# A change to a kernel

A Trainium2 kernel in Tile for eight cores. Each change is traced through the code before it is run; then its result is given, and at the end why.

## The inputs

From the reference program:

~~~python
D_MODEL = 1024
BATCH = 1
SEQ = 256
DEPTH = 1
DEC_BATCH = 1
DEC_SEQ = 2048
PAST_LEN = 512
GRID_W = 64
N_HEADS_GLA = 4
HEAD_DK = 128
HEAD_DV = 256
GLA_KDIM = N_HEADS_GLA * HEAD_DK
GLA_VDIM = N_HEADS_GLA * HEAD_DV
GATE_RANK = 16
GATE_NORM = 16.0
CHUNK = 64
N_FGROUPS = 4
FGROUP_CH = 128
FOURIER_DIM = N_FGROUPS * FGROUP_CH
ROPE_BASE = 10000.0
EPS = 1e-6
IN_DIM = 2 * GLA_KDIM + 2 * GLA_VDIM + 2 * GATE_RANK + 2 * FOURIER_DIM + 2 * D_MODEL
kernel_name = "hybrid_gla_fnet_diffusion_step"
_drawn_inputs = setup_float32
def setup_float32(seed: int = 0) -> dict:
    key = jax.random.key(0)
    ks = jax.random.split(key, 24)
    f32 = jnp.float32
    nrm = lambda k, shape, s: jax.random.normal(k, shape, f32) * s
    st_shape = (DEC_BATCH, DEPTH, N_HEADS_GLA, HEAD_DK, HEAD_DV)
    return {
        "x_prompt": nrm(ks[0], (BATCH, SEQ, D_MODEL), 1.0),
        "x_sample": nrm(ks[1], (DEC_BATCH, DEC_SEQ, D_MODEL), 1.0),
        "state_gla_fwd": nrm(ks[2], st_shape, 1.0),
        "state_gla_bwd": nrm(ks[3], st_shape, 1.0),
        "c": nrm(ks[4], (DEC_BATCH, D_MODEL), 1.0),
        "c_ctx": nrm(ks[5], (D_MODEL,), 1.0),
        "w_ada": nrm(ks[6], (DEPTH, D_MODEL, 3 * D_MODEL), 0.5 * D_MODEL ** -0.5),
        "b_ada": nrm(ks[7], (DEPTH, 3 * D_MODEL), 0.02),
        "norm_g": 1.0 + nrm(ks[8], (DEPTH, D_MODEL), 0.02),
        "w_in": nrm(ks[9], (DEPTH, D_MODEL, IN_DIM), D_MODEL ** -0.5),
        "w_alpha_fwd": nrm(ks[10], (DEPTH, GATE_RANK, GLA_KDIM), GATE_RANK ** -0.5),
        "b_alpha_fwd": nrm(ks[11], (DEPTH, GLA_KDIM), 0.02),
        "w_alpha_bwd": nrm(ks[12], (DEPTH, GATE_RANK, GLA_KDIM), GATE_RANK ** -0.5),
        "b_alpha_bwd": nrm(ks[13], (DEPTH, GLA_KDIM), 0.02),
        "gla_norm_g": 1.0 + nrm(ks[14], (DEPTH, HEAD_DV), 0.02),
        "w_four": nrm(ks[15], (DEPTH, N_FGROUPS, FGROUP_CH, FGROUP_CH), FGROUP_CH ** -0.5),
        "w_proj_a": nrm(ks[16], (DEPTH, GLA_VDIM, D_MODEL), GLA_VDIM ** -0.5),
        "w_proj_b": nrm(ks[17], (DEPTH, FOURIER_DIM, D_MODEL), FOURIER_DIM ** -0.5),
        "w_out": nrm(ks[18], (DEPTH, D_MODEL, D_MODEL), D_MODEL ** -0.5),
        "final_norm_g": 1.0 + nrm(ks[19], (D_MODEL,), 0.02),
    }
def setup_float32(seed=0):
    import zlib
    import numpy as np
    out = dict(_drawn_inputs(seed))
    spreads = {}
    factors = {'state_gla_fwd': 8.0,
     'state_gla_bwd': 8.0,
     'b_alpha_fwd': 5.591,
     'b_alpha_bwd': 5.597,
     'gla_norm_g': 8.0,
     'final_norm_g': 2.835}
    for name, (base, spread) in spreads.items():
        noise = np.random.default_rng([zlib.crc32(name.encode()), seed]).standard_normal(out[name].shape)
        drawn = base * np.exp(spread * noise) if base else spread * noise
        out[name] = __import__('jax').numpy.asarray(drawn.astype(out[name].dtype))
    for name, factor in factors.items():
        out[name] = (out[name] * factor).astype(out[name].dtype)
    return out
def setup_inputs():
    return {k: jnp.asarray(v).astype(jnp.bfloat16) for k, v in setup_float32(0).items()}
~~~

## The kernel

This version passes the check below. Parts that the changes do not touch are left out, as marked.

~~~python
import math
import ml_dtypes
import numpy as np
from concourse import bass, mybir
from concourse.libnrt import (
    PhysicalAddress,
    get_dma_mask_from_physical,
    logical_to_physical_core_id,
)
F32 = mybir.dt.float32
BF = mybir.dt.bfloat16
U16 = mybir.dt.uint16
ACT = mybir.ActivationFunctionType
ALU = mybir.AluOpType
POOL = mybir.EngineType.Pool
SP = mybir.EngineType.SP
PE = mybir.EngineType.PE
ACTE = mybir.EngineType.Activation
DVE = mybir.EngineType.DVE
EPS = 1e-6
D = 1024
NB = 9
NT = NB * 128
TT = 288
KC = 8
# ... lines 26 to 41 left out
def _bf(a):
    return np.ascontiguousarray(np.asarray(a, dtype=np.float64).astype(ml_dtypes.bfloat16))
# ... lines 44 to 60 left out
def _rope():
    n_freq = 32
    freqs = 10000.0 ** (-np.arange(n_freq) / n_freq)
    t = np.arange(2048)
    ang = np.stack([(t // 64)[:, None] * freqs, (t % 64)[:, None] * freqs], axis=1)
    c, s = np.cos(ang), np.sin(ang)
    cf = np.stack([c, c], axis=2).reshape(2048, 128)
    sf = np.stack([-s, s], axis=2).reshape(2048, 128)
    tab = np.stack([cf, sf], axis=1)
    return _bf(tab.reshape(2, 8, 128, 2, 128).transpose(0, 2, 1, 3, 4))
def _dft(n, half, cols):
    out = []
    for s in range(2):
        k = 2 * np.arange(cols) + s
        t = np.arange(half)
        ph = 2 * np.pi * ((t[:, None] * k[None, :]) % n) / n
        sc = 1.0 / math.sqrt(n * 128)
        out.append(np.stack([np.cos(ph) * sc, -np.sin(ph) * sc], axis=1))
    return np.stack(out)
def _peer(arm, rank):
    logical = arm.logical - arm.logical % 8 + rank
    phys = logical_to_physical_core_id(logical, arm.node_id_4, trn_type="TRN2")
    mask = get_dma_mask_from_physical(int(arm) % 128, phys)
    return PhysicalAddress.from_phys(phys, node_id=arm.node_id_4), mask
def _pair_masks(arm, me):
    out, used = {}, 0
    for dst in sorted(range(8), key=lambda r: (r // 4 == me // 4, r)):
        pa, m = _peer(arm, dst)
        e = [i for i in range(16) if (m & ~used) >> i & 1][:2]
        mk = sum(1 << i for i in e)
        used |= mk
        out[dst] = (pa, mk)
    return out
EVEN, ODD = [0, 2, 4, 6], [1, 3, 5, 7]
def kernel(tc, ins, outs):
# ... lines 96 to 118 left out
    with (
        tc.tile_pool(name="cst", bufs=1) as P,
        tc.tile_pool(name="big", bufs=5) as BIG,
        tc.tile_pool(name="rot", bufs=2) as R,
        tc.tile_pool(name="dr", bufs=1, space=bass.MemoryType.DRAM) as DR,
        tc.tile_pool(name="ps", bufs=7, space=bass.MemoryType.PSUM) as PS,
        tc.tile_pool(name="px", bufs=1, space=bass.MemoryType.PSUM) as PX,
    ):
        def ps(shape, dt=F32):
            return PS.tile(shape, dt, name="ps", tag="ps")
        def big(shape):
            return BIG.tile(shape, BF, name="big", tag="big")
        def ct(shape, dt, name, tag=None):
            return P.tile(shape, dt, name=name, tag=tag or name)
        def k1(shape, dt, name):
            return R.tile(shape, dt, name=name, tag="k1", bufs=8)
        def row(name):
            return R.tile([128, D], BF, name=name, tag="row", bufs=4)
# ... lines 137 to 139 left out
        xgp = ct([128, 4, KC, 32], BF, "xgp")
        up = ct([128, NT], BF, "up")
        rst = ct([128, 2, 256], BF, "rst")
        oA = [ct([128, 4, 2, 160], BF, "oA0"), ct([128, 4, 2, 128], BF, "oA1")]
        fA = ct([128, 4, 2, 128], BF, "fA")
        fAp = ct([128, 4, 2, 16], BF, "fAp")
        yd = DR.tile([8, 128, D], BF, name="yd")
        yw = [DR.tile([8, 64, D], BF, name=f"yw{i}") for i in range(2)]
        yp = DR.tile([8, 32, D], BF, name="yp")
        yst = DR.tile([8, 128, 256], BF, name="yst")
        with tc.collective(
            replica_groups=[list(range(8))],
            shared_outs=[
                allr[:], xg0[:], xg1[:], xgp[:], up[:], rst[:], oA[0][:], oA[1][:], fA[:], fAp[:],
                yd[:], yw[0][:], yw[1][:], yp[:], yst[:],
            ],
            sems=17,
        ) as cc, tc.manual_schedule(engines={PE, POOL, ACTE, DVE, SP}):
            (
                s_ada, s_x0, s_x1, s_xp, s_u, s_st, s_oa, s_ob, s_f, s_fp, s_y0, s_y1, s_y2, s_y3, s_ys, s_adl, s_xl,
            ) = cc.sems
            crow = ct([64, 128], BF, "crow")
            nc.vector.memset(crow[:], 0.0)
            cst = ct([128, 9 * 128 + 5], BF, "cst")
            xt = [ct([128, D], BF, f"xt{i}") for i in range(3)]
            w_ada = ct([128, KC, 384], BF, "w_ada")
            wa_src = ins["w_ada"][0].rearrange("(k p) n -> p k n", p=128)
            w1 = ct([128, KC, 544], BF, "w1")
            wu = ct([128, KC, 128], BF, "wu")
            wz = ct([128, 512], BF, "wz", "fst")
            nc.vector.memset(wz[:], 0.0)
            nc.sync.dma_start(out=crow[0:8, :], in_=ins["c"][0].rearrange("(k p) -> k p", p=128))
            nc.scalar.dma_start(out=crow[8:16, :], in_=ins["c_ctx"].rearrange("(k p) -> k p", p=128))
            nc.scalar.dma_start(out=cst[:, 0:128], in_=consts[:, 0:128])
            nc.sync.dma_start(out=xt[0][:], in_=ins["x_sample"][0, 0:128, :])
            nc.sync.dma_start(out=w_ada[:, 4:8, :], in_=wa_src[:, 4:8, :])
            nc.scalar.dma_start(out=w_ada[:, 0:4, :], in_=wa_src[:, 0:4, :])
# ... lines 177 to 204 left out
            def after(inst, dep):
                tc.add_manual_dep(
                    inst.ins if hasattr(inst, "ins") else inst,
                    (dep.ins if hasattr(dep, "ins") else dep).name,
                    mybir.DependencyInfo(mybir.DependencyClass.Sync, mybir.DependencyReason.DATA),
                    reason="order",
                )
# ... lines 212 to 215 left out
            nc.vector.memset(ln_scl[:], math.log(scl))
            def rsqrt(o, i, scale, np_=128, bias=0.0):
                nc.scalar.activation(o, i, ACT.Ln, bias=epst[0:np_, :], scale=scale)
                nc.scalar.activation(o, o, ACT.Exp, bias=bias, scale=-0.5)
            def warm(n):
                pw_ = ps([128, 512])
                for _ in range(n):
                    nc.tensor.matmul(pw_[:], wz[:, 0:128], wz[:], start=True, stop=True)
# ... lines 224 to 229 left out
            xs_ = [row("xs") for _ in range(3)]
            def xsq(b, np_):
                if b == 1:
                    nc.vector.scalar_tensor_tensor(
                        xs_[b][:], xt[b][:], 1.0, xt[b][:], ALU.mult, ALU.mult, accum_out=ss[:, b : b + 1]
                    )
                else:
                    nc.scalar.activation(
                        xs_[b][0:np_, :], xt[b][0:np_, :], ACT.Square, accum_out=ss[0:np_, b : b + 1]
                    )
            def xscale(b, np_):
                nc.vector.tensor_scalar(xs_[b][0:np_, :], xt[b][0:np_, :], rs[0:np_, b : b + 1], None, ALU.mult)
            def xtr(b, np_):
                pt = ps([128, KC, 128], BF)
                for k in range(KC):
                    nc.tensor.transpose(
                        pt[:, k, 0:np_], xs_[b][0:np_, k * 128 : (k + 1) * 128], ident[0:np_, 0:np_]
                    )
                return pt
            def xevac(b, pt, np_):
                a_ = nc.scalar.copy(xh[b][:, 0:4, :], pt[:, 0:4, 0:np_])
                v_ = nc.vector.tensor_copy(xh[b][:, 4:8, :], pt[:, 4:8, 0:np_])
                return a_, v_
# ... lines 253 to 306 left out
            gr = nc.vector.tensor_tensor(arow[:, 1, :], af[:], arow[:, 0, :], ALU.subtract)
            inc = cc.remote_dma_broadcast_einops(
                allr[:], arow[:], remote_sem=s_ada, repeat="R p h f -> S p R h f", local_sem=s_adl
            )
            cc.wait_inc(s_ada, inc, acquire=[allr[:]])
            xsq(1, 128)
            i_ = nc.sync.dma_start(out=w1[:, :, 0:256], in_=w_in[:, :, bass.ds(grp * 256 + 1024, 256)])
            after(i_, gr)
            nc.sync.dma_start(out=w1[:, :, 288:416], in_=w_in[:, :, bass.ds(grp * 128, 128)])
            w1_last = nc.sync.dma_start(out=w1[:, :, 416:544], in_=w_in[:, :, bass.ds(grp * 128 + 512, 128)])
            nc.sync.dma_start(out=rope[:], in_=rope_t[bass.ds(hs, 1)].rearrange("o p b c f -> p (o b) c f"))
            nc.sync.dma_start(out=wal[0:16, 0:128], in_=ins["w_alpha_fwd"][0])
            nc.sync.dma_start(out=wal[16:32, 128:256], in_=ins["w_alpha_bwd"][0])
            nc.sync.dma_start(out=wal[32:33, 0:128], in_=ins["b_alpha_fwd"][:, :])
            nc.sync.dma_start(out=wal[32:33, 128:256], in_=ins["b_alpha_bwd"][:, :])
            warm(5)
            rsqrt(rs[:, 1:2], ss[:, 1:2], 1.0 / D)
            xsq(2, 32)
            rsqrt(rs[0:32, 2:3], ss[0:32, 2:3], 1.0 / D, 32)
            xscale(1, 128)
            pt1 = xtr(1, 128)
            xscale(2, 32)
            ptp = xtr(2, 32)
            warm(4)
            p = ps([128, 16], BF)
            nc.tensor.transpose(p[:], crow[32:48, :], ident[32:48, 32:48])
            nrm = ct([128, 16], F32, "nrm")
            nc.vector.tensor_copy(nrm[:], p[:])
            pa_ = ps([128, 18, 2])
            for r in range(6):
                for h in range(2):
                    nc.tensor.matmul(
                        pa_[:, 3 * r : 3 * r + 3, :].rearrange("p j c -> p (j c)"), allr[:, r, h, :],
                        ident[0:6, 0:6], start=h == 0, stop=h == 1,
                    )
            sh = ct([128, KC, 2], F32, "sh")
            sca = ct([128, KC, 2], F32, "sca")
            nc.vector.scalar_tensor_tensor(
                sca[:], pa_[:, 8:16, :], 1.0,
                nrm[:, 0:8].rearrange("p (k o) -> p k o", o=1).broadcast_to([128, KC, 2]),
                ALU.add, ALU.mult,
            )
            nc.vector.tensor_copy(sh[:], pa_[:, 0:8, :])
            hT = ct([128, KC, NT], BF, "hT")
            hTt = ct([128, KC, TT], BF, "hTt")
            def aff(eng, o, i, k, cnd):
                return eng.tensor_scalar(
                    o, i, sca[:, k, cnd : cnd + 1], sh[:, k, cnd : cnd + 1], ALU.mult, ALU.add
                )
            cc.wait_inc(s_x0, 16, acquire=[xg0[:]])
            for k in range(KC):
                o_ = hT[:, k, 0:1024].rearrange("p (r i t) -> p r i t", r=4, i=2)[:, :, 0, :]
                if k in (2, 4, 7):
                    nc.scalar.activation(
                        o_, xg0[:, :, k, :], ACT.Identity, bias=sh[:, k, 0:1], scale=sca[:, k, 0:1]
                    )
                else:
                    aff(nc.vector, o_, xg0[:, :, k, :], k, 0)
            for i_ in xevac(1, pt1, 128):
                after(i_, w1_last)
            xevac(2, ptp, 32)
            send_x(1, xg1, s_x1)
            send_x(2, xgp, s_xp)
            cc.wait_inc(
                s_adl, nc.gpsimd.remote_dma_broadcast_local_sem_inc, acquire_for_writing=[arow[:]],
                block_collective=True,
            )
            cc.wait_inc(s_xl, 16, acquire_for_writing=[xh[0][:]], block_collective=True)
            v_ = ct([128, NB, 256], BF, "v")
            sga = ct([128, NB, 256], BF, "sga")
# ... lines 377 to 386 left out
            def bl(t, b0, n, st):
                return t[:, b0 : b0 + (n - 1) * st + 1 : st]
# ... lines 389 to 421 left out
            def gaunit(bs):
                pg = ps([128, 2, 256])
                for i, b in enumerate(bs):
                    for k in range(KC):
                        nc.tensor.matmul(
                            pg[:, i, :], hT[:, k, b * 128 : (b + 1) * 128], wga[:, k, :],
                            start=k == 0, stop=k == KC - 1,
                        )
                nc.scalar.activation(sga[:, bs[0] : bs[-1] + 1, :], pg[:, 0 : len(bs), :], ACT.Silu)
            def rtr(b):
                pr_ = ps([33, 128], BF)
                nc.tensor.transpose(pr_[:], rn_of[b][:], ident)
                nc.scalar.copy(rT[:, b, :], pr_[:])
            def gates(bs):
# ... lines 436 to 440 left out
                ab = R.tile([128, 2, 256], F32, name="gab")
# ... lines 442 to 448 left out
            def umat(bs):
                n = len(bs)
                st = bs[1] - bs[0] if n > 1 else 1
                pu = ps([128, 4, 128])
                for k in range(KC):
                    mv = bl(hT[:, k, :].rearrange("p (b t) -> p b t", b=NB), bs[0], n, st)
                    nc.tensor.matmul(pu[:, 0:n, :], wu[:, k, :], mv, start=k == 0, stop=k == KC - 1)
                nc.scalar.copy(bl(uo[:].rearrange("p (b t) -> p b t", b=NB), bs[0], n, st), pu[:, 0:n, :])
# ... lines 457 to 459 left out
            px_ = PX.tile([128, 37], F32, name="px")
# ... lines 461 to 493 left out
            AB = ua[:, NT : 3 * NT].rearrange("p (b c f) -> p b c f", b=NB, c=2)
            fS = ct([128, 1026], BF, "fS")
            fTp = ct([128, 8, 16], BF, "fTp")
            def abmat(b0, n):
                pab = ps([128, 2, 256])
                for i in range(n):
                    nc.tensor.matmul(
                        pab[:, i, :], um[:, (b0 + i) * 128 : (b0 + i + 1) * 128], csw[:], start=True, stop=True
                    )
                cp = nc.scalar.copy if n == 1 else nc.vector.tensor_copy
                cp(AB[:, b0 : b0 + n, :, :].rearrange("p b c f -> p b (c f)"), pab[:, 0:n, :])
# ... lines 505 to 524 left out
            main(2)
            cc.wait_inc(s_x1, 16, acquire=[xg1[:]])
            gx = ct([128, 1], BF, "gx")
            gate_x = nc.gpsimd.tensor_copy(gx[:], xg1[:, 0, 0, 0:1])
            for k in range(KC):
# ... lines 530 to 532 left out
                )
            def bulk(out, in_, gate=None):
                i_ = nc.sync.dma_start(out=out, in_=in_)
                if gate is not None:
                    after(i_, gate)
# ... lines 538 to 557 left out
            rtr(2)
            cc.wait_inc(s_xp, 16, acquire=[xgp[:]])
            for k in range(KC):
                aff(
# ... lines 562 to 581 left out
            pw = ps([128, 256])
            nc.tensor.matmul(pw[:, 0:128], Ccos, wfour[:], start=True, stop=True)
            nc.tensor.matmul(pw[:, 128:256], Csin, wfour[:], start=True, stop=True)
            nc.vector.tensor_copy(csw[:], pw[:])
            main(5)
            rtr(1)
            decays(EVEN)
            rtr(3)
            cc.wait_inc(s_u, 8, acquire=[up[:]])
            um_inst = nc.vector.scalar_tensor_tensor(um, uo[:], sgn, up[:], ALU.mult, ALU.add)
            wmg = []
            gate = um_inst
            for u in range(4):
                t = big([128, KC, 512])
                bulk(t[:], w_in[:, :, 4128 + 512 * u : 4128 + 512 * (u + 1)], gate)
                gate = None
                wmg.append(t)
            fgb = ct([128, D], BF, "fgb")
            bulk(fgb[:], ins["final_norm_g"].rearrange("(o d) -> o d", o=1).broadcast_to([128, D]))
            xw = ct([128, 2, 512], BF, "xw", "xt1")
            xm = ct([128, 1024], BF, "xm", "xt2")
            xq, fgq, fgw = xm[:, 0:256], xm[:, 256:512], xm[:, 512:1024]
            for c in range(4):
                cs_ = slice(256 * c, 256 * (c + 1))
                bulk(xq[32 * c : 32 * c + 32, :], ins["x_prompt"][0][:, cs_])
                bulk(
                    fgq[32 * c : 32 * c + 32, :],
                    ins["final_norm_g"][cs_].rearrange("(o d) -> o d", o=1).broadcast_to([32, 256]),
                )
            for c in range(2):
                cs_ = slice(512 * c, 512 * (c + 1))
                bulk(
                    xw[64 * c : 64 * c + 64, :, :],
                    ins["x_sample"][0, 128:256, cs_].rearrange("(w t) f -> t w f", w=2),
                )
                bulk(
                    fgw[64 * c : 64 * c + 64, :],
                    ins["final_norm_g"][cs_].rearrange("(o d) -> o d", o=1).broadcast_to([64, 512]),
                )
            wgb = big([128, KC, 512])
            bulk(wgb[:], w_in[:, :, 3616:4128])
            wpb = big([128, 4, D])
            bulk(wpb[:], ins["w_proj_b"][0].rearrange("(k p) n -> p k n", p=128))
            wpa, wo = [], []
            for lst, nm in ((wpa, "w_proj_a"), (wo, "w_out")):
                for u in range(2):
                    t = big([128, KC, 512])
                    bulk(t[:], ins[nm][0].rearrange("(k p) n -> p k n", p=128)[:, :, 512 * u : 512 * (u + 1)])
                    lst.append(t)
            main(7)
            rtr(5)
# ... lines 633 to 649 left out
            def dftblk(tb):
                mv = dftu[tb // 4][:, tb % 4]
                nc.tensor.matmul(pP[:], AB[:, tb, 0, :], mv[:, 0, :], start=tb == 0, stop=tb == 7)
                nc.tensor.matmul(pQ[:], AB[:, tb, 1, :], mv[:, 1, :], start=tb == 0, stop=tb == 7)
# ... lines 654 to 661 left out
            Qs = R.tile([128, 512], F32, name="Qs", tag="gab")
# ... lines 663 to 684 left out
            def dstates(d, pair):
                pd = ps([128, 2, 256])
                for i, n in enumerate(pair):
                    nc.tensor.matmul(pd[:, i, :], ke[d][:, n, :], v_[:, n, :], start=True, stop=True)
                    pds[d, n] = pd[:, i, :]
# ... lines 690 to 719 left out
            th = ct([128, 16, TT], BF, "th", "w1")
            def mgunit(obs, lo, n):
                pm = ps([128, len(obs), n])
                for i, ob in enumerate(obs):
                    for k in range(KC):
                        nc.tensor.matmul(
                            pm[:, i, :], wmg[ob // 4][:, k, (ob % 4) * 128 : (ob % 4 + 1) * 128],
                            hTt[:, k, lo : lo + n], start=k == 0, stop=k == KC - 1,
                        )
                nc.scalar.activation(th[:, obs[0] : obs[-1] + 1, lo : lo + n], pm[:], ACT.Tanh, scale=0.5)
            def gbunit(obs, lo, n):
                pm = ps([128, len(obs), n])
                for i, ob in enumerate(obs):
                    for k in range(KC):
                        nc.tensor.matmul(
                            pm[:, i, :], wgb[:, k, ob * 128 : (ob + 1) * 128], hTt[:, k, lo : lo + n],
                            start=k == 0, stop=k == KC - 1,
                        )
                nc.scalar.activation(gbs[:, obs[0] : obs[-1] + 1, lo : lo + n], pm[:], ACT.Silu)
            def grp(n_obs, m):
                return [list(range(i, min(i + m, n_obs))) for i in range(0, n_obs, m)]
# ... lines 741 to 757 left out
            for arm in tc.SwitchCoreId([POOL], n=256):
# ... lines 759 to 764 left out
                )
            cc.wait_inc(s_st, 8, acquire=[rst[:]])
            gaunit([8])
            for o in range(12):
# ... lines 769 to 786 left out
            for n in range(8):
                for d in range(2):
                    pos = n if d == 0 else 7 - n
                    if pos == 0:
                        nc.vector.tensor_scalar(Sb[:, n, d, :], Ini[:, d, :], ex[:, d, 0, 0:1], None, ALU.mult)
                    else:
                        nc.vector.scalar_tensor_tensor(
                            Sb[:, n, d, :], Ini[:, d, :], cdm[:, d, pos : pos + 1], Lm[:, n, d, :], ALU.mult, ALU.add
                        )
            for d in range(2):
                nc.vector.scalar_tensor_tensor(
                    fst[:, d, :], Inp[:, d, :], ex[:, d, 8, 1:2], pdS[:, d, :], ALU.mult, ALU.add
                )
            ssq = ct([128, NB], F32, "ssq")
            ro = ct([128, NB], F32, "ro")
            ogs = {}
            def outp(bs):
                n = len(bs)
                b0 = bs[0]
                po = ps([128, 2, 256])
                for i, b in enumerate(bs):
                    nc.tensor.matmul(po[:, i, :], sT[:, b, :], v_[:, b, :], start=True, stop=False)
                    nc.tensor.matmul(po[:, i, :], qd[0][:, b, :], Sb[:, b, 0, :], start=False, stop=False)
                    nc.tensor.matmul(po[:, i, :], qd[1][:, b, :], Sb[:, b, 1, :], start=False, stop=True)
                for i, b in enumerate(bs):
                    jk = k1([128, 256], BF, "jk")
                    nc.scalar.activation(jk[:], po[:, i, :], ACT.Square, accum_out=ssq[:, b : b + 1])
                rr = bl(ro, b0, n, 2)
                rsqrt(rr, bl(ssq, b0, n, 2), scl * scl / 256, bias=ln_scl[:])
                for i, b in enumerate(bs):
                    og = k1([128, 256], BF, "og")
                    nc.vector.scalar_tensor_tensor(
                        og[:], po[:, i, :], ro[:, b : b + 1], sga[:, b, :], ALU.mult, ALU.mult
                    )
                    ogs[b] = og
            def otr(bs):
                b0 = bs[0]
                pt = ps([128, 2, 2, 128], BF)
                for i, b in enumerate(bs):
                    for h in range(2):
                        nc.tensor.transpose(pt[:, i, h, :], ogs[b][:, h * 128 : (h + 1) * 128], ident)
                for h in range(2):
                    g_ = nrm[:, 8 + h : 9 + h]
                    if b0 < 8:
                        nc.vector.tensor_scalar(
                            oT[b0 % 2][:, b0 // 2 : b0 // 2 + 2, h, 0:128], pt[:, :, h, :], g_, None, ALU.mult
                        )
                    else:
                        nc.vector.tensor_scalar(
                            oT[0][:, :, h, 128:160], pt[:, 0, h, :].rearrange("p (d f) -> p d f", d=4),
                            g_, None, ALU.mult,
                        )
            def send_o(w, sem):
                for arm in tc.SwitchCoreId([POOL], n=256):
                    me = arm.logical % 8
                    tr = []
                    for d in range(4):
                        pa, m = _peer(arm, me // 4 * 4 + d)
                        tr.append(
                            bass.RemoteDMATransfer(
                                dma_engine_mask=0xF << (4 * d),
                                srcs=[oT[w][:, d].rearrange("p h t -> p (h t)")],
                                dsts=[
                                    bass.Dst(
                                        oA[w][:, me % 4].rearrange("p h t -> p (h t)"),
                                        rid=pa.rid, pnc=pa.pnc, write_sem=sem.sem,
                                    )
                                ],
                            )
                        )
                    cc.remote_dma_fused(tr)
                cc.wait_inc(sem, 16, acquire=[oA[w][:]])
            gbf = allr[:, 5:8, 0, :]
            gbc = ct([128, D], BF, "gbc")
            gbm = ct([128, 768], BF, "gbm")
            gbq, gbw = gbm[:, 0:256], gbm[:, 256:768]
            cc.wait_inc(s_fp, 16, acquire=[fAp[:]])
            cc.wait_inc(s_f, 16, acquire=[fA[:]])
            def fmul(c0, n, src):
                nc.vector.tensor_tensor(
                    fg[:, :, c0 : c0 + n].rearrange("p g (m s) -> p g s m", s=2), src,
                    gbs[:, :, c0 : c0 + n].rearrange("p g (m s) -> p g s m", s=2), ALU.mult,
                )
            def projb(obs, lo, n):
                pt = ps([128, len(obs), n])
                for i, ob in enumerate(obs):
                    for g in range(4):
                        nc.tensor.matmul(
                            pt[:, i, :], wpb[:, g, ob * 128 : (ob + 1) * 128], fg[:, g, lo : lo + n],
                            start=g == 0, stop=g == 3,
                        )
                a2 = a2s[:, obs[0] : obs[-1] + 1, lo : lo + n]
                nc.vector.scalar_tensor_tensor(
                    a2, th[:, 8 + obs[0] : 8 + obs[-1] + 1, lo : lo + n], 1.0, pt[:], ALU.add, ALU.mult
                )
                return a2
            def proja(obs, lo, n, a2):
                pt = ps([128, len(obs), n])
                for i, ob in enumerate(obs):
                    c0 = (ob % 4) * 128
                    for k in range(KC):
                        nc.tensor.matmul(
                            pt[:, i, :], wpa[ob // 4][:, k, c0 : c0 + 128], oA[0 if lo == 0 else 1][:, k // 2, k % 2, :],
                            start=k == 0, stop=k == KC - 1,
                        )
                a1 = k1([128, len(obs) * n], BF, "a1")
                a1 = a1[:].rearrange("p (o t) -> p o t", t=n)
                nc.vector.scalar_tensor_tensor(
                    a1, th[:, obs[0] : obs[-1] + 1, lo : lo + n], 1.0, pt[:], ALU.add, ALU.mult
                )
                nc.vector.tensor_tensor(mT[:, obs[0] : obs[-1] + 1, lo : lo + n], a1, a2, ALU.add)
            s2 = ct([128, 4], F32, "s2")
            r2 = ct([128, 4], F32, "r2")
            def store(parts, dst, sem, out):
                n = len(parts)
                t, f = dst.shape[1], D // n
                for arm in tc.SwitchCoreId([POOL], n=256):
                    me = arm.logical % 8
                    if me:
                        pa, m = _peer(arm, 0)
                        eng = [i for i in range(16) if m >> i & 1]
                        cc.remote_dma_fused(
                            [
                                bass.RemoteDMATransfer(
                                    dma_engine_mask=sum(1 << i for i in eng[c::n]), srcs=[parts[c]],
                                    dsts=[
                                        bass.Dst(
                                            dst[me, :, f * c : f * (c + 1)], rid=pa.rid, pnc=pa.pnc,
                                            write_sem=sem.sem,
                                        )
                                    ],
                                )
                                for c in range(n)
                            ]
                        )
                    else:
                        cc.wait_inc(sem, 3 * 16 + 4 * 8, acquire=[dst])
                for arm in tc.SwitchCoreId([SP], n=256):
                    if arm.logical % 8 == 0:
                        for c in range(n):
                            nc.sync.dma_start(out=out[0, :, f * c : f * (c + 1)], in_=parts[c])
                        nc.sync.dma_start(out=out[1:8], in_=dst[1:8])
            ysv = outs[1][0].rearrange("(r t) d -> r t d", r=8)
            def wave0():
                y0 = row("y0")
                yt = row("yt")
                for h in range(2):
                    pz = ps([128, 512])
                    for k in range(KC):
                        nc.tensor.matmul(
                            pz[:], mT[:, k, 0:128], wo[h][:, k, :], start=k == 0, stop=k == KC - 1
                        )
                    hh = slice(512 * h, 512 * (h + 1))
                    nc.vector.tensor_tensor(y0[:, hh], pz[:], gbc[:, hh], ALU.mult)
                    nc.vector.tensor_tensor(y0[:, hh], y0[:, hh], xt[0][:, hh], ALU.add)
                nc.scalar.activation(yt[:], y0[:], ACT.Square, accum_out=s2[:, 0:1])
                rsqrt(r2[:, 0:1], s2[:, 0:1], 1.0 / D)
                nc.vector.scalar_tensor_tensor(yt[:], y0[:], r2[:, 0:1], fgb[:], ALU.mult, ALU.mult)
                store([yt[:]], yd[:], s_y0, ysv[:, 0:128, :])
            def wavec(i, ng, lo, gbv, xv, fgv, dstage, sem, out, mid=None):
                m, n = 128 // ng, D // ng
                pz = ps([128, n])
                for k in range(KC):
                    for c in range(ng):
                        f0 = n * c
                        nc.tensor.matmul(
                            pz[m * c : m * c + m, :], mT[:, k, lo : lo + m],
                            wo[f0 // 512][:, k, f0 % 512 : f0 % 512 + n],
                            start=k == 0, stop=k == KC - 1,
                        )
                    if k == 6 and mid is not None:
                        mid()
                yq = k1([128, n], BF, "yq")
                jq = k1([128, n], BF, "jq")
                nc.vector.tensor_tensor(yq[:], pz[:], gbv, ALU.mult)
                nc.vector.tensor_tensor(yq[:], yq[:], xv, ALU.add)
                nc.scalar.activation(jq[:], yq[:], ACT.Square, accum_out=s2[:, i : i + 1])
                return yq, jq, i, ng, fgv, dstage, sem, out
            def wavef(yq, jq, i, ng, fgv, dstage, sem, out):
                m, n = 128 // ng, D // ng
                pf_ = ps([128, 1])
                nc.tensor.matmul(pf_[:], fold[:, 0 if ng == 4 else 1, :], s2[:, i : i + 1], start=True, stop=True)
                rsqrt(r2[:, i : i + 1], pf_[:], 1.0 / D)
                nc.vector.scalar_tensor_tensor(jq[:], yq[:], r2[:, i : i + 1], fgv, ALU.mult, ALU.mult)
                store([jq[m * c : m * c + m, :] for c in range(ng)], dstage[:], sem, out)
            def wave64(w, mid=None):
                lo = 128 + 64 * w
                return wavec(1 + w, 2, lo + 32, gbw, xw[:, w, :], fgw, yw[w], (s_y1, s_y2)[w], ysv[:, lo : lo + 64, :], mid)
            def wave_p():
                return wavec(3, 4, 128, gbq, xq, fgq, yp, s_y3, outs[0][0].rearrange("(r t) d -> r t d", r=8))
            GA = [[0, 1, 2], [3, 4, 5], [6, 7]]
            GB = [[0, 1, 2, 3], [4, 5, 6, 7]]
            def gate_rows():
                for h in range(2):
                    pgc = ps([128, 512])
                    for i in range(4):
                        ch = 16 + 4 * h + i
                        nc.tensor.matmul(
                            pgc[:, 128 * i : 128 * (i + 1)], selt[:, 2 * (ch % 3), :],
                            gbf[:, ch // 3 - 5, :], start=True, stop=True,
                        )
                    nc.scalar.mul(gbc[:, 512 * h : 512 * (h + 1)], pgc[:], 0.5)
                    nc.vector.tensor_scalar(
                        gbw[64 * h : 64 * h + 64, :], pgc[64 * h : 64 * h + 64, :], 0.5, None, ALU.mult
                    )
                pgq = ps([128, 256])
                for c in range(4):
                    for i in range(2):
                        ch = 16 + 2 * c + i
                        nc.tensor.matmul(
                            pgq[32 * c : 32 * c + 32, 128 * i : 128 * (i + 1)], selt[:, 2 * (ch % 3) + 1, 0:32],
                            gbf[:, ch // 3 - 5, :], start=True, stop=True,
                        )
                nc.scalar.mul(gbq, pgq[:], 0.5)
            NLE, SILU = "natural_log_exp_and_others", "silu_and_others"
            nc.scalar.preload_act_table_set(NLE)
            outp([8])
            outp([0, 2])
            outp([4, 6])
            mgunit([12], 0, TT)
            mgunit([13], 0, TT)
            mgunit([14], 0, TT)
            otr([8])
            otr([0, 2])
            otr([4, 6])
            send_o(0, s_oa)
            for arm in tc.SwitchCoreId([POOL], n=256):
                me = arm.logical % 8
                pa, m = _peer(arm, 0)
                cc.remote_dma(
                    yst[me], fst[:, 1, :] if me < 4 else fst[:, 0, :],
                    remote_sem=s_ys, pid=pa.pnc, routing_id=pa.rid, dma_engine_mask=m,
                )
                if me == 0:
                    cc.wait_inc(s_ys, 4 * 16 + 4 * 8, acquire=[yst[:]])
            for arm in tc.SwitchCoreId([SP], n=256):
                if arm.logical % 8 == 0:
                    nc.sync.dma_start(out=outs[2][0, 0].rearrange("h k v -> h k v"), in_=yst[4:8])
                    nc.sync.dma_start(out=outs[3][0, 0].rearrange("h k v -> h k v"), in_=yst[0:4])
            outp([1, 3])
            outp([5, 7])
            nc.scalar.preload_act_table_set(SILU)
            for o in range(4):
                gbunit([o], 0, TT)
            mgunit([15], 0, TT)
            gate_rows()
            otr([1, 3])
            otr([5, 7])
            send_o(1, s_ob)
            fmul(0, 128, fA[:, :, :, 0:64])
            fmul(128, 32, fAp[:])
            fmul(160, 128, fA[:, :, :, 64:128])
            nc.scalar.preload_act_table_set(NLE)
            for o in GA:
                a2 = projb(o, 0, 160)
                proja(o, 0, 160, a2)
            wave0()
            w_c = wave_p()
            b2b = [projb(o, 160, 128) for o in GB]
            for o, a2 in zip(GB, b2b):
                proja(o, 160, 128, a2)
                if o[0] == 0:
                    wavef(*w_c)
            w_a = wave64(0)
            w_b = wave64(1, lambda: wavef(*w_a))
            wavef(*w_b)
~~~

## The check

Each version is built for the chip and then run in the instruction-level simulator with its race detector on. The run must end, and the outputs must be finite and agree with the reference within bounds. A version can fail by a data race, a semaphore race, a deadlock, NaN or inf, wrong values, a read of memory that it has not written, or a refusal by the build. The simulator fills memory that was never written with NaN and refuses most reads of bytes that still belong to an earlier tile. Tile gives a tile its slot at its first write; tiles of one tag take their slots in the order in which the code first writes them, while other ready work may be reordered; a deadlock over slots is found when the kernel is built.

## Change 1, to the kernel above

~~~diff
--- before.py
+++ after.py
@@ -143,20 +143,19 @@
         oA = [ct([128, 4, 2, 160], BF, "oA0"), ct([128, 4, 2, 128], BF, "oA1")]
         fA = ct([128, 4, 2, 128], BF, "fA")
         fAp = ct([128, 4, 2, 16], BF, "fAp")
-        yd = DR.tile([8, 128, D], BF, name="yd")
-        yw = [DR.tile([8, 64, D], BF, name=f"yw{i}") for i in range(2)]
+        yw = [DR.tile([8, (64, 64, 64, 32, 32)[i], D], BF, name=f"yw{i}") for i in range(5)]
         yp = DR.tile([8, 32, D], BF, name="yp")
         yst = DR.tile([8, 128, 256], BF, name="yst")
         with tc.collective(
             replica_groups=[list(range(8))],
             shared_outs=[
                 allr[:], xg0[:], xg1[:], xgp[:], up[:], rst[:], oA[0][:], oA[1][:], fA[:], fAp[:],
-                yd[:], yw[0][:], yw[1][:], yp[:], yst[:],
+                *[y[:] for y in yw], yp[:], yst[:],
             ],
-            sems=17,
+            sems=20,
         ) as cc, tc.manual_schedule(engines={PE, POOL, ACTE, DVE, SP}):
             (
-                s_ada, s_x0, s_x1, s_xp, s_u, s_st, s_oa, s_ob, s_f, s_fp, s_y0, s_y1, s_y2, s_y3, s_ys, s_adl, s_xl,
+                s_ada, s_x0, s_x1, s_xp, s_u, s_st, s_oa, s_ob, s_f, s_fp, s_y0, s_y1, s_y2, s_y3, s_y4, s_y5, s_yl, s_ys, s_adl, s_xl,
             ) = cc.sems
             crow = ct([64, 128], BF, "crow")
             nc.vector.memset(crow[:], 0.0)
@@ -320,18 +319,13 @@
             nc.sync.dma_start(out=wal[32:33, 0:128], in_=ins["b_alpha_fwd"][:, :])
             nc.sync.dma_start(out=wal[32:33, 128:256], in_=ins["b_alpha_bwd"][:, :])
             warm(5)
-            rsqrt(rs[:, 1:2], ss[:, 1:2], 1.0 / D)
-            xsq(2, 32)
-            rsqrt(rs[0:32, 2:3], ss[0:32, 2:3], 1.0 / D, 32)
-            xscale(1, 128)
-            pt1 = xtr(1, 128)
-            xscale(2, 32)
-            ptp = xtr(2, 32)
-            warm(4)
             p = ps([128, 16], BF)
             nc.tensor.transpose(p[:], crow[32:48, :], ident[32:48, 32:48])
             nrm = ct([128, 16], F32, "nrm")
             nc.vector.tensor_copy(nrm[:], p[:])
+            rsqrt(rs[:, 1:2], ss[:, 1:2], 1.0 / D)
+            xscale(1, 128)
+            pt1 = xtr(1, 128)
             pa_ = ps([128, 18, 2])
             for r in range(6):
                 for h in range(2):
@@ -347,6 +341,10 @@
                 ALU.add, ALU.mult,
             )
             nc.vector.tensor_copy(sh[:], pa_[:, 0:8, :])
+            xsq(2, 32)
+            rsqrt(rs[0:32, 2:3], ss[0:32, 2:3], 1.0 / D, 32)
+            xscale(2, 32)
+            ptp = xtr(2, 32)
             hT = ct([128, KC, NT], BF, "hT")
             hTt = ct([128, KC, TT], BF, "hTt")
             def aff(eng, o, i, k, cnd):
@@ -596,10 +594,9 @@
                 bulk(t[:], w_in[:, :, 4128 + 512 * u : 4128 + 512 * (u + 1)], gate)
                 gate = None
                 wmg.append(t)
-            fgb = ct([128, D], BF, "fgb")
-            bulk(fgb[:], ins["final_norm_g"].rearrange("(o d) -> o d", o=1).broadcast_to([128, D]))
-            xw = ct([128, 2, 512], BF, "xw", "xt1")
+            xw = [ct([128, 2, 512], BF, "xw0", "xt0"), ct([128, 512], BF, "xw1")]
             xm = ct([128, 1024], BF, "xm", "xt2")
+            xr = ct([128, 2, 256], BF, "xr", "xt1")
             xq, fgq, fgw = xm[:, 0:256], xm[:, 256:512], xm[:, 512:1024]
             for c in range(4):
                 cs_ = slice(256 * c, 256 * (c + 1))
@@ -608,12 +605,17 @@
                     fgq[32 * c : 32 * c + 32, :],
                     ins["final_norm_g"][cs_].rearrange("(o d) -> o d", o=1).broadcast_to([32, 256]),
                 )
+                bulk(
+                    xr[32 * c : 32 * c + 32, :, :],
+                    ins["x_sample"][0, 192:256, cs_].rearrange("(w t) f -> t w f", w=2),
+                )
             for c in range(2):
                 cs_ = slice(512 * c, 512 * (c + 1))
                 bulk(
-                    xw[64 * c : 64 * c + 64, :, :],
-                    ins["x_sample"][0, 128:256, cs_].rearrange("(w t) f -> t w f", w=2),
-                )
+                    xw[0][64 * c : 64 * c + 64, :, :],
+                    ins["x_sample"][0, 0:128, cs_].rearrange("(w t) f -> t w f", w=2),
+                )
+                bulk(xw[1][64 * c : 64 * c + 64, :], ins["x_sample"][0, 128:192, cs_])
                 bulk(
                     fgw[64 * c : 64 * c + 64, :],
                     ins["final_norm_g"][cs_].rearrange("(o d) -> o d", o=1).broadcast_to([64, 512]),
@@ -800,6 +802,8 @@
             ssq = ct([128, NB], F32, "ssq")
             ro = ct([128, NB], F32, "ro")
             ogs = {}
+            jk = ct([128, 256], BF, "jk")
+            ogt = [ct([128, n, 256], BF, f"og{i}", f"xh{i}") for i, n in enumerate((4, 4, 1))]
             def outp(bs):
                 n = len(bs)
                 b0 = bs[0]
@@ -809,14 +813,13 @@
                     nc.tensor.matmul(po[:, i, :], qd[0][:, b, :], Sb[:, b, 0, :], start=False, stop=False)
                     nc.tensor.matmul(po[:, i, :], qd[1][:, b, :], Sb[:, b, 1, :], start=False, stop=True)
                 for i, b in enumerate(bs):
-                    jk = k1([128, 256], BF, "jk")
                     nc.scalar.activation(jk[:], po[:, i, :], ACT.Square, accum_out=ssq[:, b : b + 1])
                 rr = bl(ro, b0, n, 2)
                 rsqrt(rr, bl(ssq, b0, n, 2), scl * scl / 256, bias=ln_scl[:])
                 for i, b in enumerate(bs):
-                    og = k1([128, 256], BF, "og")
+                    og = ogt[b // 4][:, b % 4, :]
                     nc.vector.scalar_tensor_tensor(
-                        og[:], po[:, i, :], ro[:, b : b + 1], sga[:, b, :], ALU.mult, ALU.mult
+                        og, po[:, i, :], ro[:, b : b + 1], sga[:, b, :], ALU.mult, ALU.mult
                     )
                     ogs[b] = og
             def otr(bs):
@@ -857,9 +860,8 @@
                     cc.remote_dma_fused(tr)
                 cc.wait_inc(sem, 16, acquire=[oA[w][:]])
             gbf = allr[:, 5:8, 0, :]
-            gbc = ct([128, D], BF, "gbc")
-            gbm = ct([128, 768], BF, "gbm")
-            gbq, gbw = gbm[:, 0:256], gbm[:, 256:768]
+            gbm = ct([128, 1024], BF, "gbm")
+            gbq, gbw, gbr = gbm[:, 0:256], gbm[:, 256:768], gbm[:, 768:1024]
             cc.wait_inc(s_fp, 16, acquire=[fAp[:]])
             cc.wait_inc(s_f, 16, acquire=[fA[:]])
             def fmul(c0, n, src):
@@ -895,9 +897,11 @@
                     a1, th[:, obs[0] : obs[-1] + 1, lo : lo + n], 1.0, pt[:], ALU.add, ALU.mult
                 )
                 nc.vector.tensor_tensor(mT[:, obs[0] : obs[-1] + 1, lo : lo + n], a1, a2, ALU.add)
-            s2 = ct([128, 4], F32, "s2")
-            r2 = ct([128, 4], F32, "r2")
+            s2 = ct([128, 6], F32, "s2")
+            r2 = ct([128, 6], F32, "r2")
+            srcs = []
             def store(parts, dst, sem, out):
+                srcs.extend(parts)
                 n = len(parts)
                 t, f = dst.shape[1], D // n
                 for arm in tc.SwitchCoreId([POOL], n=256):
@@ -917,7 +921,8 @@
                                     ],
                                 )
                                 for c in range(n)
-                            ]
+                            ],
+                            local_sem=s_yl,
                         )
                     else:
                         cc.wait_inc(sem, 3 * 16 + 4 * 8, acquire=[dst])
@@ -927,22 +932,6 @@
                             nc.sync.dma_start(out=out[0, :, f * c : f * (c + 1)], in_=parts[c])
                         nc.sync.dma_start(out=out[1:8], in_=dst[1:8])
             ysv = outs[1][0].rearrange("(r t) d -> r t d", r=8)
-            def wave0():
-                y0 = row("y0")
-                yt = row("yt")
-                for h in range(2):
-                    pz = ps([128, 512])
-                    for k in range(KC):
-                        nc.tensor.matmul(
-                            pz[:], mT[:, k, 0:128], wo[h][:, k, :], start=k == 0, stop=k == KC - 1
-                        )
-                    hh = slice(512 * h, 512 * (h + 1))
-                    nc.vector.tensor_tensor(y0[:, hh], pz[:], gbc[:, hh], ALU.mult)
-                    nc.vector.tensor_tensor(y0[:, hh], y0[:, hh], xt[0][:, hh], ALU.add)
-                nc.scalar.activation(yt[:], y0[:], ACT.Square, accum_out=s2[:, 0:1])
-                rsqrt(r2[:, 0:1], s2[:, 0:1], 1.0 / D)
-                nc.vector.scalar_tensor_tensor(yt[:], y0[:], r2[:, 0:1], fgb[:], ALU.mult, ALU.mult)
-                store([yt[:]], yd[:], s_y0, ysv[:, 0:128, :])
             def wavec(i, ng, lo, gbv, xv, fgv, dstage, sem, out, mid=None):
                 m, n = 128 // ng, D // ng
                 pz = ps([128, n])
@@ -970,42 +959,51 @@
                 nc.vector.scalar_tensor_tensor(jq[:], yq[:], r2[:, i : i + 1], fgv, ALU.mult, ALU.mult)
                 store([jq[m * c : m * c + m, :] for c in range(ng)], dstage[:], sem, out)
             def wave64(w, mid=None):
-                lo = 128 + 64 * w
-                return wavec(1 + w, 2, lo + 32, gbw, xw[:, w, :], fgw, yw[w], (s_y1, s_y2)[w], ysv[:, lo : lo + 64, :], mid)
+                lo = (0, 64, 160)[w]
+                t0 = 64 * w
+                xv = xw[0][:, w, :] if w < 2 else xw[1][:]
+                return wavec(w, 2, lo, gbw, xv, fgw, yw[w], (s_y0, s_y1, s_y2)[w], ysv[:, t0 : t0 + 64, :], mid)
+            def wave32(w, mid=None):
+                t0 = 192 + 32 * w
+                return wavec(
+                    4 + w, 4, t0 + 32, gbr, xr[:, w, :], fgq, yw[3 + w], (s_y4, s_y5)[w], ysv[:, t0 : t0 + 32, :], mid
+                )
             def wave_p():
                 return wavec(3, 4, 128, gbq, xq, fgq, yp, s_y3, outs[0][0].rearrange("(r t) d -> r t d", r=8))
             GA = [[0, 1, 2], [3, 4, 5], [6, 7]]
             GB = [[0, 1, 2, 3], [4, 5, 6, 7]]
             def gate_rows():
-                for h in range(2):
-                    pgc = ps([128, 512])
+                pgw = ps([128, 512])
+                for c in range(2):
                     for i in range(4):
-                        ch = 16 + 4 * h + i
+                        ch = 16 + 4 * c + i
                         nc.tensor.matmul(
-                            pgc[:, 128 * i : 128 * (i + 1)], selt[:, 2 * (ch % 3), :],
+                            pgw[64 * c : 64 * c + 64, 128 * i : 128 * (i + 1)], selt[:, 2 * (ch % 3), 0:64],
                             gbf[:, ch // 3 - 5, :], start=True, stop=True,
                         )
-                    nc.scalar.mul(gbc[:, 512 * h : 512 * (h + 1)], pgc[:], 0.5)
-                    nc.vector.tensor_scalar(
-                        gbw[64 * h : 64 * h + 64, :], pgc[64 * h : 64 * h + 64, :], 0.5, None, ALU.mult
-                    )
-                pgq = ps([128, 256])
-                for c in range(4):
-                    for i in range(2):
-                        ch = 16 + 2 * c + i
-                        nc.tensor.matmul(
-                            pgq[32 * c : 32 * c + 32, 128 * i : 128 * (i + 1)], selt[:, 2 * (ch % 3) + 1, 0:32],
-                            gbf[:, ch // 3 - 5, :], start=True, stop=True,
-                        )
-                nc.scalar.mul(gbq, pgq[:], 0.5)
+                nc.scalar.mul(gbw, pgw[:], 0.5)
+                pgq = ps([128, 2, 256])
+                for cnd in range(2):
+                    for c in range(4):
+                        for i in range(2):
+                            ch = 16 + 2 * c + i
+                            nc.tensor.matmul(
+                                pgq[32 * c : 32 * c + 32, cnd, 128 * i : 128 * (i + 1)],
+                                selt[:, 2 * (ch % 3) + cnd, 0:32],
+                                gbf[:, ch // 3 - 5, :], start=True, stop=True,
+                            )
+                nc.scalar.mul(gbr, pgq[:, 0, :], 0.5)
+                nc.scalar.mul(gbq, pgq[:, 1, :], 0.5)
             NLE, SILU = "natural_log_exp_and_others", "silu_and_others"
             nc.scalar.preload_act_table_set(NLE)
             outp([8])
             outp([0, 2])
             outp([4, 6])
+            outp([1, 3])
+            outp([5, 7])
+            nc.scalar.preload_act_table_set(SILU)
             mgunit([12], 0, TT)
             mgunit([13], 0, TT)
-            mgunit([14], 0, TT)
             otr([8])
             otr([0, 2])
             otr([4, 6])
@@ -1023,16 +1021,14 @@
                 if arm.logical % 8 == 0:
                     nc.sync.dma_start(out=outs[2][0, 0].rearrange("h k v -> h k v"), in_=yst[4:8])
                     nc.sync.dma_start(out=outs[3][0, 0].rearrange("h k v -> h k v"), in_=yst[0:4])
-            outp([1, 3])
-            outp([5, 7])
-            nc.scalar.preload_act_table_set(SILU)
+            mgunit([14], 0, TT)
+            mgunit([15], 0, TT)
             for o in range(4):
                 gbunit([o], 0, TT)
-            mgunit([15], 0, TT)
-            gate_rows()
             otr([1, 3])
             otr([5, 7])
             send_o(1, s_ob)
+            gate_rows()
             fmul(0, 128, fA[:, :, :, 0:64])
             fmul(128, 32, fAp[:])
             fmul(160, 128, fA[:, :, :, 64:128])
@@ -1040,13 +1036,24 @@
             for o in GA:
                 a2 = projb(o, 0, 160)
                 proja(o, 0, 160, a2)
-            wave0()
+            w_0 = wave64(0)
+            w_1 = wave64(1)
             w_c = wave_p()
-            b2b = [projb(o, 160, 128) for o in GB]
+            wavef(*w_0)
+            b2b = [projb(GB[0], 160, 128)]
+            wavef(*w_1)
+            b2b.append(projb(GB[1], 160, 128))
             for o, a2 in zip(GB, b2b):
                 proja(o, 160, 128, a2)
                 if o[0] == 0:
                     wavef(*w_c)
-            w_a = wave64(0)
-            w_b = wave64(1, lambda: wavef(*w_a))
-            wavef(*w_b)
+            w_2 = wave64(2)
+            w_3 = wave32(0)
+            w_4 = wave32(1, lambda: wavef(*w_2))
+            wavef(*w_3)
+            wavef(*w_4)
+            for arm in tc.SwitchCoreId([POOL], n=256):
+                me = arm.logical % 8
+                if me:
+                    _, m = _peer(arm, 0)
+                    cc.wait_inc(s_yl, 6 * bin(m).count("1"), acquire_for_writing=srcs, block_collective=True)
~~~

### Trace

1. The diff, in order.
- `yd` goes; `yw` becomes five DRAM stages of 64, 64, 64, 32, 32 rows. `sems` goes from 17 to 20, adding `s_y4`, `s_y5`, `s_yl`.
- The `p`/`nrm` transpose moves up, the block-2 work moves after `sh`, and one `warm(4)` goes.
- `fgb` goes. `xw[0]` takes tag `xt0`, `xw[1]` its own tag, `xr` tag `xt1`.
- `jk` becomes one constant tile. `og` becomes slices of `ogt[0..2]` on tags `xh0`, `xh1`, `xh2`.
- `gbc` goes and `gbm` widens to 1024. `s2`/`r2` get 6 columns.
- `store` records its sources and passes `local_sem=s_yl`.
- `wave0` gives way to `wave64(0..2)` and `wave32(0..1)`. `gate_rows` is rewritten, calls are reordered, and a final `s_yl` wait is added.

2. Semaphore count. Ten names run from `s_ada` to `s_fp`, six from `s_y0` to `s_y5`, then `s_yl, s_ys, s_adl, s_xl`: 20 names for 20 semaphores. The six stores use `s_y0, s_y1, s_y3, s_y2, s_y4, s_y5`, each once, so no two share an arrival count.

3. Reordered head. `xs_[2]` is first written by `xsq(2, 32)`, then overwritten by `xscale` and read by `xtr`. `ptp` exists before `xevac(2, ptp, 32)`. `p` reads `crow[32:48]`, whose writer precedes it in left-out lines; the passing code reads it near the same place, with no dependency on the moved lines. `pt1`, `pa_`, `p` and `ptp` need at most four of seven banks.

4. Tags `xt*`. `xw[0]` is 2·512·2 = 2048 B, equal to `xt[0]`. The old `wave0` was the late reader of `xt[0]` and is gone; the remaining printed readers are local engine instructions, which Tile tracks. `xr` (1024 B) fits in `xt1`. All four 32-row groups of `xr` and both 64-row groups of `xw[0]` and `xw[1]` are filled.

5. Wave indices. The token columns of `mT` are 0:128 sample, 128:160 prompt, 160:288 sample.
- `wave64(0)` reads 0:64, `wave64(1)` 64:128, `wave64(2)` 160:224.
- `wave32(0)` has t0 = 192 and lo = 224; `wave32(1)` has t0 = 224 and reads 256:288, the last column of TT.
- Output rows are 0, 64, 128, 192 and 224, covering all 256. The `s2` columns are 0, 1, 3, 2, 4, 5, all distinct.
- `mT` 0:160 is complete after `GA`, and 160:288 after both `GB` trips. Values come out right.

6. `gate_rows`. `pgw` is one 2 KiB bank, with 64-row outputs at partitions 0 and 64. `pgq` is [128, 2, 256] fp32, also one bank. Each matmul is a complete group with `start=True, stop=True`. By the Trainium skill's PSUM page a start clears bits, not data, so finished neighbours survive. `selt` index `2*(ch%3)+cnd` matches the old choices (0 sample, 1 prompt). `gbr` and `gbq` are written before their waves.

7. Are `k1` slots enough, given that `srcs` are named again at the very end? Each `jq` stays held until the last wait.
- After `w_0, w_1, w_c`: three `yq` and three `jq`, 6 of 8.
- `wavef(w_0)` and `wavef(w_1)` free two `yq`, leaving 4. The `a1` of each `GB` group makes 5 or 6, and `wavef(w_c)` frees another `yq`.
- `w_2` brings 3 held `jq` to 5 tiles, `w_3` to 7.
- In `w_4`, `mid()` runs `wavef(*w_2)` at k = 6, before the new `yq` is allocated, so 6 remain. The two new tiles make 8.

Eight of eight, given that a slot comes from the free pool. `jk` and `og` no longer load this tag, so no cycle forms.

8. Final wait. Six fused stores run per sender. `eng[c::n]` splits the mask without loss for n = 2 and 4, so each store uses popcount(m) engines and the total is `6 * bin(m).count("1")`. The arrival wait `3 * 16 + 4 * 8` fits masks of 16 and 8 engines. Core 0 sends nothing and skips the wait.

9. Single `jk`. ScalarE writes it repeatedly and nobody reads it; that queue is strict FIFO and Tile orders the overwrites. Dropping rotation harms nothing.

10. `ogt` on `xh0`, `xh1`, `xh2`. Sizes: `ogt[0]` and `ogt[1]` are 2048 B, `ogt[2]` is 512 B, the size of eight 32-column blocks. Who read those bytes? Remote DMAs did, among others: `send_x(1, xg1, s_x1)` and `send_x(2, xgp, s_xp)` read what `xevac` put in `xh[1]` and `xh[2]`. The only printed source release for an `xh` tile is `cc.wait_inc(s_xl, 16, acquire_for_writing=[xh[0][:]], block_collective=True)`, which names `xh[0]` alone and counts 16, one send's worth. The body of `send_x` and the tags of `xh` are left out; the names in the diff indicate those slots.

11. Does another wait cover `xh[1]` and `xh[2]`? `cc.wait_inc(s_x1, 16, acquire=[xg1[:]])` counts data arriving here; it does not show all of this core's own outgoing reads done. `s_xp` is likewise an arrival. `s_adl` covers `arow`. `s_st` and `s_u` each count 8, too few for a whole group's acknowledgement. `s_f` could indirectly imply that group peers consumed the blocks, but its wait acquires `fA`, which the `og` write does not touch. The DMA page of the Trainium skill says that only the full completion semaphore shows a DMA is done, and issue order does not. The change itself follows that rule for `store` by adding `s_yl`, yet adds nothing for these two sources.

12. First trip: `outp([8])` has DVE write `ogt[2][:, 0, :]` over `xh[2]`. `outp([4, 6])` then writes `ogt[1]` over `xh[1]`. Both overwrite a remote DMA source for which no printed wait shows completion. In real time the reads are long done, so values would likely be right, but a race detector judges by order. `ogt[0]`, over `xh[0]`, is covered by the `s_xl` wait.

13. Space. `fgb` and `gbc` free 4096 B; `gbm` adds 512, `xw1` 1024 and `jk` 512. The total shrinks.

14. Weighing. Slots, counts, shapes and values all close. What stays open is the reuse of `xh1` and `xh2` without a local completion wait, met first at `outp([8])`. The left-out `send_x` could carry the missing order, so this is not certain. The forecast is a data race between the outgoing remote DMA's read and the `og` write.

Verdict before the run: it fails with a data race (chance of passing: 42 in 100).

### Result

The version passed the check.

## Why change 1 passed

A near version deadlocked:

~~~text
concourse.bass_interp.DeadlockException: Deadlock detected!
 Core 4 deadlocked waiting for Sem97 (barrier_Pool_Activation_PE_DVE_SP_release), sem=0 is_ge 1 in instruction I-22492
 Core 4 deadlocked waiting for Sem97 (barrier_Pool_Activation_PE_DVE_SP_release), sem=0 is_ge 1 in instruction I-22490
~~~

From that version to this one:

~~~diff
--- before.py
+++ after.py
@@ -900,6 +900,7 @@
             s2 = ct([128, 6], F32, "s2")
             r2 = ct([128, 6], F32, "r2")
-            sent, srcs = {}, []
+            srcs = []
             def store(parts, dst, sem, out):
+                srcs.extend(parts)
                 n = len(parts)
                 t, f = dst.shape[1], D // n
@@ -924,6 +925,4 @@
                             local_sem=s_yl,
                         )
-                        sent[me] = sent.get(me, 0) + len(eng)
-                        srcs.extend(parts)
                     else:
                         cc.wait_inc(sem, 3 * 16 + 4 * 8, acquire=[dst])
@@ -1057,3 +1056,4 @@
                 me = arm.logical % 8
                 if me:
-                    cc.wait_inc(s_yl, sent[me], acquire_for_writing=srcs, block_collective=True)
+                    _, m = _peer(arm, 0)
+                    cc.wait_inc(s_yl, 6 * bin(m).count("1"), acquire_for_writing=srcs, block_collective=True)
~~~

The riskiest place is the closing wait on `s_yl`, a new semaphore whose count the code must state exactly. The near version collected it while tracing arms: `sent[me] = sent.get(me, 0) + len(eng)` ran inside `for arm in tc.SwitchCoreId([POOL], n=256)`, while `me = arm.logical % 8`. With n=256, each `me` is met in 32 arms, so each of the six stores added `len(eng)` 32 times, though a core executes one arm. `3 * 16 + 4 * 8` points to 8 engines for the far half, core 4 likely among them: 6 * 8 = 48 increments arrive, while `sent[4]` would be 1536.

With `block_collective=True` this is a real Pool wait, and it never ends. The message names only the barrier release on Sem97 at I-22492 and I-22490, not `s_yl`; likely these are other engines of core 4 held at the barrier that Pool never reaches. Dropping the flag would not help, since every announced count is waited for at kernel end.

The passing line `6 * bin(m).count("1")` is computed afresh per arm: six stores, each splitting `eng[c::n]` without loss. The deciding rule, that a wait for a core's own sends must equal what its executed arms produce, comes from the code. The pass is the simulator's; a chip run is not run.

The trace in hindsight. Step 14 went wrong. It turned the question of steps 10 to 12, whether `xh[1]` and `xh[2]` may be overwritten, into a data race, though the body of `send_x` is left out. Step 11 assumed without support that, where no printed wait shows completion, nothing else orders these reads. The printed `cc.wait_inc(s_xl, 16, acquire_for_writing=[xh[0][:]], block_collective=True)` declares the release of `xh[0]`; how the reads of the other two are ordered depends on the left-out body of `send_x`, so the printed lines could not carry a verdict. Its remark that `s_st` and `s_u` count too few for a group's acknowledgement was also guesswork.

Step 8 did close the decisive place: count, split and both mask sizes are right. It did not ask how often an arm body is traced, which is harmless here because the count is no longer accumulated. Step 7's eight of eight slots recounts correctly, as do the 20 semaphores of step 2. The second concern, slots, is no fault in the passing version.

To carry over. When a wait's count is gathered in Python inside `SwitchCoreId` arms, check how many arms share the key, because every arm is traced and only one executes. Compare the total with what one core's executed arms really increment.
